# A change to a kernel

A Trainium2 kernel in Tile for eight cores. Each change is traced through the code before it is run; then its result is given, and at the end why.

## The inputs

From the reference program:

~~~python
D_MODEL = 2048
BATCH = 1
SEQ = 1024
DEPTH = 1
PLE_DIM = 256
ATTN_WIDTH = D_MODEL // 2
POOL_WIDTH = D_MODEL - ATTN_WIDTH
HEAD_DIM = 64
N_HEADS = ATTN_WIDTH // HEAD_DIM
N_KV_HEADS = max(1, N_HEADS // 8)
KV_GROUP = N_HEADS // N_KV_HEADS
WINDOW = 128
BLOCK = WINDOW
POOL_WINDOWS = (2, 4, 8, 16)
N_POOL_GROUPS = len(POOL_WINDOWS)
POOL_GROUP_DIM = POOL_WIDTH // N_POOL_GROUPS
REL_BUCKETS = 32
REL_MAX_DIST = 128
LN_EPS = 1e-5
DEEPNORM_ALPHA = (2.0 * DEPTH) ** 0.25
DEEPNORM_BETA = (8.0 * DEPTH) ** -0.25
Q_COLS = N_HEADS * HEAD_DIM
KV_COLS = N_KV_HEADS * HEAD_DIM
SPLIT_SIZES = (Q_COLS, KV_COLS, KV_COLS, ATTN_WIDTH, POOL_WIDTH, POOL_WIDTH)
SPLIT_POINTS = tuple(int(c) for c in np.cumsum(SPLIT_SIZES)[:-1])
IN_COLS = int(sum(SPLIT_SIZES))
kernel_name = "hymba_swa_sink_pool_deepnorm"
_drawn_inputs = setup_float32
def setup_float32(seed: int = 0) -> dict:
    key = jax.random.key(0)
    ks = jax.random.split(key, 14)
    f32 = jnp.float32
    x = jax.random.normal(ks[0], (BATCH, SEQ, D_MODEL), f32)
    p = jax.random.normal(ks[1], (DEPTH, BATCH, SEQ, PLE_DIM), f32)
    w_in = jax.random.normal(ks[2], (DEPTH, D_MODEL, IN_COLS), f32) * D_MODEL ** -0.5
    b_in = jax.random.normal(ks[3], (DEPTH, IN_COLS), f32) * 0.02
    w_out = jax.random.normal(ks[4], (DEPTH, D_MODEL, D_MODEL), f32) * (D_MODEL ** -0.5 * DEEPNORM_BETA)
    attn_sinks = jax.random.normal(ks[5], (DEPTH, N_HEADS), f32) * 0.5
    rel_bias = jax.random.normal(ks[6], (REL_BUCKETS, N_HEADS), f32) * 0.1
    w_pool = jax.random.normal(ks[7], (DEPTH, N_POOL_GROUPS, POOL_GROUP_DIM, POOL_GROUP_DIM), f32) * POOL_GROUP_DIM ** -0.5
    pool_scale = 1.0 + 0.1 * jax.random.normal(ks[8], (DEPTH, POOL_WIDTH), f32)
    w_ple = jax.random.normal(ks[9], (DEPTH, PLE_DIM, D_MODEL), f32) * PLE_DIM ** -0.5
    w_gate_ple = jax.random.normal(ks[10], (DEPTH, D_MODEL, D_MODEL), f32) * D_MODEL ** -0.5
    ln_gain = 1.0 + 0.02 * jax.random.normal(ks[11], (DEPTH, D_MODEL), f32)
    ln_bias = 0.02 * jax.random.normal(ks[12], (DEPTH, D_MODEL), f32)
    return {"x": x, "p": p, "w_in": w_in, "b_in": b_in, "w_out": w_out,
            "attn_sinks": attn_sinks, "rel_bias": rel_bias, "w_pool": w_pool,
            "pool_scale": pool_scale, "w_ple": w_ple, "w_gate_ple": w_gate_ple,
            "ln_gain": ln_gain, "ln_bias": ln_bias}
def setup_float32(seed=0):
    import zlib
    import numpy as np
    out = dict(_drawn_inputs(seed))
    spreads = {}
    factors = {'b_in': 8.0,
     'attn_sinks': 61.315,
     'rel_bias': 26.333,
     'pool_scale': 3.58,
     'ln_gain': 8.44,
     'ln_bias': 8.442}
    for name, (base, spread) in spreads.items():
        noise = np.random.default_rng([zlib.crc32(name.encode()), seed]).standard_normal(out[name].shape)
        drawn = base * np.exp(spread * noise) if base else spread * noise
        out[name] = __import__('jax').numpy.asarray(drawn.astype(out[name].dtype))
    for name, factor in factors.items():
        out[name] = (out[name] * factor).astype(out[name].dtype)
    return out
def setup_inputs():
    return {k: jnp.asarray(v).astype(jnp.bfloat16) for k, v in setup_float32(0).items()}
~~~

## The kernel

This version passes the check below.

~~~python
import numpy as np
import ml_dtypes
import concourse.bass as bass
import concourse.mybir as mybir
from concourse.libnrt import (
    PhysicalAddress,
    get_dma_mask_from_physical,
    logical_to_physical_core_id,
)
from concourse.kernels.custom_comms.operand import DstId, remote_transfer
BF = mybir.dt.bfloat16
F32 = mybir.dt.float32
ACT = mybir.ActivationFunctionType
ALU = mybir.AluOpType
AX = mybir.AxisListType
ALPHA = float(2.0**0.25)
NEG = -1e30
COL4 = ("core_b", "hbm")
OQ, OKV, OG, OU, OP = 0, 1024, 1280, 2304, 3328
C_A, C_A0, C_AP, C_AH, C_PEN, C_M, C_W = 0, 128, 256, 272, 288, 290, 418
def input_shard_spec():
    return {
        "x": (None, "core_a", None),
        "p": (None, None, "core_a", None),
        "w_out": (None, None, COL4),
        "w_gate_ple": (None, None, COL4),
        "w_ple": (None, None, COL4),
        "ln_gain": (None, COL4),
        "ln_bias": (None, COL4),
        "attn_sinks": (None, COL4),
        "rel_bias": (None, COL4),
        "w_pool": (None, COL4, None, None),
        "pool_scale": (None, COL4),
    }
def _constants():
    tab = np.zeros((8, 128, C_W), np.float32)
    t = np.arange(128)
    for pid in range(8):
        r, c = divmod(pid, 4)
        w = 2 ** (c + 1)
        lag = t[None, :] - t[:, None]
        inside = (lag >= 0) & (lag < w)
        eye = np.eye(128)
        main = inside / w - eye
        first = inside / np.minimum(t + 1, w)[None, :] - eye
        lagp = lag + 128
        prev = ((lagp >= 0) & (lagp < w)) / w
        tab[pid, :, C_A : C_A + 128] = main
        tab[pid, :, C_A0 : C_A0 + 128] = first if r == 0 else main
        tab[pid, :, C_AP : C_AP + 16] = prev[:, :16]
        tab[pid, :, C_AH : C_AH + 16] = prev[:, :16] * (r == 1)
        tab[pid, :, C_PEN] = NEG if r == 0 else 0.0
        tab[pid, :, C_M : C_M + 128] = lag >= 0
    return tab.astype(ml_dtypes.bfloat16)
def _onehot():
    d = np.arange(384) - 127
    ok = (d >= 0) & (d < 128)
    df = np.maximum(d, 1).astype(np.float32)
    large = 16 + (np.log(df / np.float32(16)) / np.float32(np.log(8.0)) * np.float32(16)).astype(np.int32)
    b = np.where(d < 16, np.maximum(d, 0), np.minimum(large, 31))
    oh = np.zeros((33, 384), np.float32)
    oh[np.where(ok, b, 32), np.arange(384)] = 1.0
    return oh.astype(ml_dtypes.bfloat16)
def _routes(arm, targets, most=16):
    src = int(arm) % 128
    first = arm.logical - arm.logical % 8
    free, per, res = 0xFFFF, min(most, 16 // len(targets)), []
    for t in targets:
        phys = logical_to_physical_core_id(first + t, arm.node_id_4, trn_type="TRN2")
        ok = get_dma_mask_from_physical(src, phys) & free
        mask = sum(1 << e for e in [e for e in range(16) if ok >> e & 1][:per])
        free &= ~mask
        pa = PhysicalAddress.from_phys(phys)
        res.append((t, DstId(rid=pa.rid, pnc=pa.pnc), mask))
    return res
def kernel(tc, ins, outs):
    nc = tc.nc
    out = outs[0]
    PE, V, S, G, SP = nc.tensor, nc.vector, nc.scalar, nc.gpsimd, nc.sync
    pid = nc.partition_id(
        [mybir.EngineType.DVE, mybir.EngineType.Activation, mybir.EngineType.Pool, mybir.EngineType.SP]
    )
    c4 = pid % 4
    r2 = pid // 4
    hk = c4 // 2
    sp_pid = SP.partition_id()
    x, p, w_in, b_in = ins["x"], ins["p"], ins["w_in"], ins["b_in"]
    cst_d = nc.inline_tensor(_constants(), name="core_tables")
    oh_d = nc.inline_tensor(_onehot(), name="bucket_onehot")
    l_d = nc.dram_tensor("hankel_lines", [4, 384], BF)
    with (
        tc.sbuf_pool(name="sb", bufs=1) as sb,
        tc.sbuf_pool(name="wk", bufs=2) as wk,
        tc.psum_pool(name="ps", bufs=1) as ps,
    ):
        def acc(name="acc"):
            return ps.tile([128, 512], F32, name=name, tag="acc", bufs=4)
        def tp(name="tp"):
            return ps.tile([128, 1024], BF, name=name, tag="tp", bufs=2)
        kv_all = sb.tile([128, 9, 256], BF, name="kv_all")
        uh_all = sb.tile([128, 8, 256], BF, name="uh_all")
        bT = sb.tile([128, 8, 512], BF, name="bT")
        aT = [sb.tile([128, 8, 256], BF, name=f"aT{h}") for h in range(2)]
        st_all = [sb.tile([128, 8, 12 if i > 2 else 6], F32, name=f"st_all{i}") for i in range(5)]
        obuf = [sb.tile([128, 2, 4, 512], BF, name=f"obuf{i}") for i in range(3)]
        obuf += [sb.tile([128, 2048], BF, name=f"obuf{i}") for i in (3, 4)]
        o34 = [sb.tile([128, 256], BF, name=f"o{i}") for i in (3, 4)]
        pT2 = sb.tile([128, 8, 128], BF, name="pT2")
        spare = sb.tile([128, 6, 2], BF, name="spare")
        V.memset(spare[:], 0.0)
        shared = [spare[:, 1:6, :], kv_all[:, 1:9, :], uh_all[96:128], bT[:]] + [t[:] for t in aT + st_all + obuf + [pT2]]
        with (
            tc.collective(replica_groups=[list(range(8))], shared_outs=shared, sems=22) as cc,
            tc.manual_schedule(),
        ):
            s_kv, s_uh, s_b, s_a0, s_a1 = cc.sems[:5]
            s_a = [s_a0, s_a1]
            s_st = cc.sems[5:10]
            s_o = [cc.sems[10 + 2 * i : 12 + 2 * i] for i in range(5)]
            s_p = cc.sems[21]
            s_l = cc.sems[20]
            ident_t = sb.tile([128, 128], BF, name="ident")
            ident = ident_t[:]
            V.memset(ident, 1.0)
            G.affine_select(
                out=ident, in_=ident, compare_op=ALU.is_equal, fill=0.0, base=0, pattern=[[-1, 128]], channel_multiplier=1
            )
            wz = sb.tile([128, 512], BF, name="wz", tag="t1")
            V.memset(wz[:], 0.0)
            warm = acc("warm")
            for _ in range(5):
                PE.matmul(warm[:], lhsT=wz[:, 0:128], rhs=wz[:], start=True, stop=True)
            xn = sb.tile([128, 4, 2048], BF, name="xn", tag="big")
            wkv = sb.tile([128, 16, 256], BF, name="wkv", tag="w1")
            wu = sb.tile([128, 16, 256], BF, name="wu", tag="w2")
            wgp = sb.tile([128, 16, 256], BF, name="wgp")
            wq = sb.tile([128, 16, 256], BF, name="wq")
            wg = sb.tile([128, 16, 256], BF, name="wg")
            xv = x[0].rearrange("(i p) d -> p i d", p=128)
            wv = w_in[0].rearrange("(k p) n -> p k n", p=128)
            def ld_w(eng, t, col, k0, k1):
                eng.dma_start(out=t[:, k0:k1, :], in_=wv[:, k0:k1, col])
            def ld_x(a0, a1, eng=SP):
                eng.dma_start(out=xn[:, :, a0:a1], in_=xv[:, :, a0:a1])
            ucol = bass.ds(c4 * 256 + OU, 256)
            ld_x(0, 256)
            ld_x(256, 512, S)
            ld_w(SP, wu, ucol, 0, 4)
            ld_x(512, 768)
            ld_x(768, 1024)
            ld_w(SP, wu, ucol, 4, 8)
            ld_x(1024, 1280)
            ld_x(1280, 1536)
            oh = sb.tile([128, 384], BF, name="oh")
            V.memset(oh[:], 0.0)
            SP.dma_start(out=oh[0:33], in_=oh_d[:, :])
            relb = sb.tile([128, 128], BF, name="relb")
            V.memset(relb[:], 0.0)
            V.memset(relb[32:33, 0:4], NEG)
            SP.dma_start(out=relb[0:32, 0:4], in_=ins["rel_bias"][:, :])
            ld_w(SP, wu, ucol, 8, 12)
            ld_x(1536, 1792)
            ld_x(1792, 2048)
            ld_w(SP, wkv, bass.ds(OKV, 256), 0, 8)
            ld_w(SP, wu, ucol, 12, 16)
            kvb = sb.tile([128, 256], BF, name="kvb")
            SP.dma_start(out=kvb[:], in_=b_in[0:1, OKV : OKV + 256].broadcast_to([128, 256]))
            ld_w(SP, wkv, bass.ds(OKV, 256), 8, 16)
            for k in (0, 8):
                ld_w(SP, wq, bass.ds(c4 * 256 + OQ, 256), k, k + 8)
            cst = sb.tile([128, C_W], BF, name="cst")
            SP.dma_start(out=cst[:], in_=cst_d[bass.ds(pid, 1)].rearrange("o p f -> (o p) f"))
            cols = sb.tile([128, 8], BF, name="cols")
            for n, off in ((0, OQ), (2, OG), (4, OP)):
                SP.dma_start(
                    out=cols[:, n : n + 2],
                    in_=b_in[0, bass.ds(c4 * 256 + off, 256)].rearrange("(j p) -> p j", p=128),
                )
            SP.dma_start(out=cols[:, 6:8], in_=ins["pool_scale"][0].rearrange("(j p) -> p j", p=128))
            sink = sb.tile([128, 4], BF, name="sink")
            SP.dma_start(out=sink[:], in_=ins["attn_sinks"][0:1, :].broadcast_to([128, 4]))
            V.memset(kv_all[:, 0, :], 0.0)
            mhalf = sb.tile([128, 1], F32, name="mhalf")
            V.memset(mhalf[:], -0.5)
            xT = sb.tile([128, 16, 512], BF, name="xT")
            xTo = sb.tile([128, 16, 128], BF, name="xTo", tag="t4")
            up = [acc("up0"), acc("up1")]
            def xpose(g):
                t = tp("xtp")
                for kk in range(2):
                    kd = 2 * g + kk
                    for i in range(4):
                        o = kk * 512 + i * 128
                        PE.transpose(t[:, o : o + 128], xn[:, i, kd * 128 : (kd + 1) * 128], ident)
                dst = xT[:, 2 * g : 2 * g + 2, :]
                src = t[:].rearrange("p (k t) -> p k t", k=2)
                if g % 2 == 0:
                    V.tensor_copy(out=dst, in_=src)
                else:
                    S.copy(out=dst, in_=src)
                G.tensor_copy(out=xTo[:, 2 * g : 2 * g + 2, :], in_=xT[:, 2 * g : 2 * g + 2, bass.ds(c4 * 128, 128)])
            def umm(g):
                for k in (2 * g, 2 * g + 1):
                    for i in range(4):
                        PE.matmul(
                            up[i // 2][:, (i % 2) * 256 : (i % 2) * 256 + 256],
                            lhsT=xT[:, k, i * 128 : (i + 1) * 128],
                            rhs=wu[:, k, :],
                            start=k == 0 and i % 2 == 0,
                            stop=k == 15,
                            skip_group_check=True,
                        )
            for g in range(8):
                xpose(g)
                if g > 0:
                    umm(g - 1)
                if g == 5:
                    lp = acc("lp")
                    PE.matmul(lp[:, 0:384], lhsT=relb[:], rhs=oh[:], start=True, stop=True)
                    ls = sb.tile([4, 384], BF, name="ls")
                    V.tensor_copy(out=ls[:], in_=lp[0:4, 0:384])
                    SP.dma_start(out=l_d[:, :], in_=ls[:])
                    bias = sb.tile([128, 4, 256], BF, name="bias")
                    l_ap = l_d[:, :]
                    SP.dma_start(
                        out=bias[:],
                        in_=bass.AP(tensor=l_ap.tensor, offset=l_ap.offset, ap=[[1, 128], [384, 4], [1, 256]]),
                    )
            kvp = acc("kvp")
            for k in range(16):
                if k == 8:
                    umm(7)
                PE.matmul(kvp[:, 0:256], lhsT=xTo[:, k, :], rhs=wkv[:, k, :], start=k == 0, stop=k == 15)
            kvo = sb.tile([128, 256], BF, name="kvo")
            V.tensor_add(out=kvo[:], in0=kvp[:, 0:256], in1=kvb[:])
            inc = cc.remote_dma_broadcast_einops(
                kv_all[:, 1:9, :], kvo[:], remote_sem=s_kv, repeat="R p f -> S p R f"
            )
            cc.wait_inc(s_kv, inc, acquire=[kv_all[:, 1:9, :]])
            u = sb.tile([128, 4, 256], BF, name="u")
            for h2 in (1, 0):
                S.copy(out=u[:, 2 * h2 : 2 * h2 + 2, :], in_=up[h2][:].rearrange("p (i n) -> p i n", i=2))
            inc = cc.remote_dma_broadcast_einops(
                uh_all[96:128], u[96:128, 3, :], remote_sem=s_uh, repeat="R p f -> S p R f"
            )
            cc.wait_inc(s_uh, inc, acquire=[uh_all[96:128]])
            gain = sb.tile([128, 512], BF, name="gain")
            G.dma_start(out=gain[:], in_=ins["ln_gain"][0:1, :].broadcast_to([128, 512]))
            lnb = sb.tile([128, 512], BF, name="lnb", tag="t1")
            G.dma_start(out=lnb[:], in_=ins["ln_bias"][0:1, :].broadcast_to([128, 512]))
            for k in (0, 8):
                ld_w(SP, wg, bass.ds(c4 * 256 + OG, 256), k, k + 8)
            wpool = sb.tile([128, 2, 256], BF, name="wpool")
            SP.dma_start(out=wpool[:], in_=ins["w_pool"][0, 0].rearrange("(k p) n -> p k n", p=128))
            for k in (0, 8):
                ld_w(SP, wgp, bass.ds(c4 * 256 + OP, 256), k, k + 8)
            wgate = sb.tile([128, 16, 512], BF, name="wgate", tag="big")
            woutb = sb.tile([128, 8, 512], BF, name="woutb", tag="w1")
            wouta = sb.tile([128, 8, 512], BF, name="wouta", tag="w2")
            wple = sb.tile([128, 2, 512], BF, name="wple")
            xr = sb.tile([128, 4, 512], BF, name="xr", tag="t4")
            wgv = ins["w_gate_ple"][0].rearrange("(k p) n -> p k n", p=128)
            wov = ins["w_out"][0].rearrange("(k p) n -> p k n", p=128)
            SP.dma_start(out=wple[:], in_=ins["w_ple"][0].rearrange("(k p) n -> p k n", p=128))
            pn = sb.tile([128, 256], BF, name="pn")
            SP.dma_start(out=pn[:], in_=p[0, 0, bass.ds(c4 * 128, 128), :])
            SP.dma_start(out=xr[:, 0:3], in_=xv[:, 0:3, bass.ds(c4 * 512, 512)])
            for hh in range(2):
                SP.dma_start(
                    out=xr[hh * 64 : hh * 64 + 64, 3, :].rearrange("p (x d) -> p x d", x=2),
                    in_=x[0, 384:512, bass.ds(c4 * 512 + hh * 256, 256)].rearrange("(x r) d -> r x d", x=2),
                )
            for k in (0, 8):
                SP.dma_start(out=wgate[:, k : k + 8, :], in_=wgv[:, k : k + 8, :])
            SP.dma_start(out=woutb[:], in_=wov[:, 8:16, :])
            SP.dma_start(out=wouta[:], in_=wov[:, 0:8, :])
            colf = sb.tile([128, 8], F32, name="colf")
            V.tensor_copy(out=colf[:], in_=cols[:])
            hcol = sb.tile([128, 8], F32, name="hcol")
            V.tensor_scalar_mul(out=hcol[:], in0=cols[:], scalar1=0.5)
            sinkf = sb.tile([128, 4], F32, name="sinkf")
            V.tensor_copy(out=sinkf[:], in_=sink[:])
            def proj(w, j, name):
                a = acc(name)
                for k in range(16):
                    PE.matmul(a[:], lhsT=w[:, k, j * 128 : (j + 1) * 128], rhs=xT[:, k, :], start=k == 0, stop=k == 15)
                return a
            def silu_a(a, n):
                th = wk.tile([128, 512], BF, name="th")
                S.activation(out=th[:], in_=a[:], func=ACT.Tanh, bias=hcol[:, n : n + 1], scale=0.5)
                hb = wk.tile([128, 512], F32, name="hb", tag="f512", bufs=3)
                S.activation(out=hb[:], in_=a[:], func=ACT.Identity, bias=hcol[:, n : n + 1], scale=0.5)
                return th, hb
            def silu_b(th, hb, dst):
                V.scalar_tensor_tensor(out=dst, in0=th[:], scalar=1.0, in1=hb[:], op0=ALU.add, op1=ALU.mult)
            qT = sb.tile([128, 2, 512], BF, name="qT")
            def qproj(j):
                a = proj(wq, j, "q")
                V.tensor_scalar(
                    out=qT[:, j, :], in0=a[:], scalar1=colf[:, j : j + 1], scalar2=0.125, op0=ALU.add, op1=ALU.mult
                )
            ksel = sb.tile([128, 5, 2, 64], BF, name="ksel")
            vsel = sb.tile([128, 5, 64], BF, name="vsel")
            for d in range(2):
                V.tensor_copy(out=ksel[:, :, d, :], in_=kv_all[:, bass.ds(r2 * 4, 5), bass.ds(hk * 64, 64)])
            V.tensor_copy(out=vsel[:], in_=kv_all[:, bass.ds(r2 * 4, 5), bass.ds(hk * 64 + 128, 64)])
            qproj(0)
            kT = sb.tile([128, 640], BF, name="kT")
            t = tp("ktp")
            for j in range(5):
                PE.transpose(t[:, j * 128 : (j + 1) * 128], ksel[:, j].rearrange("p a d -> p (a d)"), ident)
            V.tensor_copy(out=kT[:], in_=t[:, 0:640])
            bias0 = sb.tile([128, 4, 256], BF, name="bias0")
            V.tensor_copy(out=bias0[:, :, 0:128], in_=bias[:, :, 0:128])
            V.tensor_scalar(
                out=bias0[:, :, 128:256],
                in0=bias[:, :, 128:256],
                scalar1=cst[:, C_PEN : C_PEN + 1],
                scalar2=None,
                op0=ALU.add,
            )
            uh = sb.tile([128, 256], BF, name="uh")
            V.memset(uh[:], 0.0)
            V.tensor_copy(out=uh[96:128, :], in_=uh_all[96:128, bass.ds(c4, 1), :].rearrange("p o f -> p (o f)"))
            qproj(1)
            sg = sb.tile([128, 2, 512], BF, name="sg")
            sgp = sb.tile([128, 2, 512], BF, name="sgp")
            ao = [sb.tile([128, 2, 256], BF, name=f"ao{h}") for h in range(2)]
            prs = {}
            pTs = {}
            def scores(i):
                bb = bias0 if i == 0 else bias
                sc = [ps.tile([128, 2, 256], F32, name="sc", tag="sc", bufs=2) for _ in range(2)]
                for h in range(4):
                    lo = (h % 2) * 64
                    PE.matmul(
                        sc[h % 2][:, h // 2, :],
                        lhsT=qT[lo : lo + 64, h // 2, i * 128 : (i + 1) * 128],
                        rhs=kT[lo : lo + 64, i * 128 : i * 128 + 256],
                        start=True,
                        stop=True,
                    )
                ss = wk.tile([128, 4, 256], F32, name="ss")
                mx = wk.tile([128, 4], F32, name="mx")
                nm = wk.tile([128, 4], F32, name="nm")
                for h in range(4):
                    V.tensor_tensor_reduce(
                        out=ss[:, h, :],
                        in0=sc[h % 2][:, h // 2, :],
                        in1=bb[:, h, ::-1],
                        scale=1.0,
                        scalar=sinkf[:, h : h + 1],
                        op0=ALU.add,
                        op1=ALU.max,
                        accum_out=mx[:, h : h + 1],
                    )
                    if h % 2:
                        pair = slice(h - 1, h + 1)
                        V.tensor_scalar_mul(out=nm[:, pair], in0=mx[:, pair], scalar1=-1.0)
                        V.tensor_max(out=ss[:, pair, 0:128], in0=ss[:, pair, 0:128], in1=ss[:, pair, 128:256])
                prs[i] = ss, mx, nm
            def softmax(i):
                ss, mx, nm = prs[i]
                es = wk.tile([128, 4], F32, name="es")
                V.tensor_sub(out=es[:], in0=sinkf[:], in1=mx[:])
                den = wk.tile([128, 4], F32, name="den")
                pr = wk.tile([128, 4, 128], BF, name="pr")
                for h in range(4):
                    S.activation(
                        out=pr[:, h, :], in_=ss[:, h, 0:128], func=ACT.Exp, bias=nm[:, h : h + 1], accum_out=den[:, h : h + 1]
                    )
                S.activation(out=es[:], in_=es[:], func=ACT.Exp)
                prs[i] = (pr, den, es)
            def normal(i):
                pr, den, es = prs[i]
                V.tensor_add(out=den[:], in0=den[:], in1=es[:])
                rd = wk.tile([128, 4], F32, name="rd")
                V.reciprocal(out=rd[:], in_=den[:])
                for h in range(4):
                    V.tensor_scalar(
                        out=pr[:, h, :], in0=pr[:, h, :], scalar1=rd[:, h : h + 1], scalar2=None, op0=ALU.mult
                    )
                prs[i] = pr
            def step(i, w, j, n, dst, before=(), after=()):
                a = proj(w, j, "g")
                for f in before:
                    f()
                scores(i)
                t = silu_a(a, n)
                softmax(i)
                silu_b(*t, dst)
                for f in after:
                    f()
                normal(i)
            def transp(i):
                pc = prs[i]
                t = tp("ptp")
                for h in range(4):
                    PE.transpose(t[:, h * 128 : h * 128 + 128], pc[:, h, :], ident)
                pT = wk.tile([128, 3, 4, 128], BF, name="pT")
                S.copy(out=pT[:, 2], in_=t[:, 0:512].rearrange("p (h q) -> p h q", h=4))
                mask = cst[:, C_M : C_M + 128].rearrange("p (o q) -> p o q", o=1).broadcast_to([128, 4, 128])
                G.tensor_tensor(out=pT[:, 1], in0=pT[:, 2], in1=mask, op=ALU.mult)
                G.tensor_sub(out=pT[:, 0], in0=pT[:, 2], in1=pT[:, 1])
                pTs[i] = pT
            def pv(i):
                pT = pTs[i]
                av = acc("av")
                for h in range(4):
                    lo = (h % 2) * 64
                    for kk in range(2):
                        PE.matmul(
                            av[lo : lo + 64, (h // 2) * 128 : (h // 2) * 128 + 128],
                            lhsT=vsel[:, i + kk, :],
                            rhs=pT[:, kk, h, :],
                            start=kk == 0,
                            stop=kk == 1,
                        )
                V.tensor_tensor(
                    out=ao[i // 2][:, :, (i % 2) * 128 : (i % 2) * 128 + 128],
                    in0=av[:, 0:256].rearrange("p (j q) -> p j q", j=2),
                    in1=sg[:, :, i * 128 : (i + 1) * 128],
                    op=ALU.mult,
                )
            def gather(src, dst, sem):
                for arm in tc.SwitchCoreId([mybir.EngineType.Pool], n=256):
                    rk = arm.logical % 8
                    c = rk % 4
                    cc.remote_dma_fused(
                        [
                            remote_transfer(
                                dst_ids=[d],
                                dma_engine_mask=m,
                                remote_sem=sem.sem,
                                src=src[:],
                                dst=dst[:, 2 * c : 2 * c + 2, :],
                            )
                            for _, d, m in _routes(arm, range(rk - c, rk - c + 4))
                        ]
                    )
                cc.wait_inc(sem, 16, acquire=[dst[:]])
            res = sb.tile([128, 4, 512], F32, name="res")
            def rowmm(dst, terms, i):
                for n, (lhs, rhs) in enumerate(terms):
                    se = dict(start=n == 0, stop=n == len(terms) - 1)
                    if i < 3:
                        PE.matmul(dst[:], lhsT=lhs, rhs=rhs, **se)
                        continue
                    for hh in range(2):
                        PE.matmul(
                            dst[hh * 64 : hh * 64 + 64, 0:256], lhsT=lhs, rhs=rhs[:, hh * 256 : hh * 256 + 256], **se
                        )
            def rows(i):
                return slice(i * 128, i * 128 + 128) if i < 3 else slice(i * 64 + 192, i * 64 + 256)
            def width(i):
                return 512 if i < 3 else 256
            def cell(t, i):
                return t[:, i, :] if i < 3 else t[:, 3, i * 256 - 768 : i * 256 - 512]
            def gate(i):
                parts = gate_a(i)
                gate_b(i, *parts)
                gate_c(i, *parts)
            def gate_a(i):
                ts, w = rows(i), width(i)
                gp_ = acc("gate")
                rowmm(gp_, [(xT[:, k, ts], wgate[:, k, :]) for k in range(16)], i)
                pp = acc("ple")
                blk, t0 = ts.start // 128, ts.start % 128
                rowmm(pp, [(pT2[:, 2 * blk + k, t0 : t0 + ts.stop - ts.start], wple[:, k, :]) for k in range(2)], i)
                th = wk.tile([128, 512], F32, name="gth", tag="f512", bufs=3)[:, 0:w]
                S.activation(out=th, in_=gp_[:, 0:w], func=ACT.Tanh, scale=0.5)
                return th, pp[:, 0:w]
            def gate_b(i, th, pp):
                V.scalar_tensor_tensor(out=th, in0=th, scalar=1.0, in1=pp, op0=ALU.add, op1=ALU.mult)
            def gate_c(i, th, pp):
                V.scalar_tensor_tensor(out=cell(res, i), in0=cell(xr, i), scalar=ALPHA, in1=th, op0=ALU.mult, op1=ALU.add)
            step(0, wg, 0, 2, sg[:, 0, :])
            step(1, wg, 1, 3, sg[:, 1, :])
            pTo = sb.tile([128, 2, 128], BF, name="pTo")
            t = tp("petp")
            for k in range(2):
                PE.transpose(t[:, k * 128 : k * 128 + 128], pn[:, k * 128 : (k + 1) * 128], ident)
            S.mul(out=pTo[:], in_=t[:, 0:256].rearrange("p (k t) -> p k t", k=2), mul=0.5)
            gather(pTo, pT2, s_p)
            step(2, wgp, 0, 4, sgp[:, 0, :], [lambda: transp(0)])
            diff = sb.tile([128, 2, 512], BF, name="diff")
            def pool_diff():
                for ch in range(2):
                    dp = ps.tile([128, 512], F32, name="dp", tag="tp", bufs=2)
                    cs = slice(ch * 128, ch * 128 + 128)
                    for i in range(4):
                        o = i * 128
                        am = C_A0 if i == 0 else C_A
                        PE.matmul(dp[:, o : o + 128], lhsT=u[:, i, cs], rhs=cst[:, am : am + 128], start=True, stop=False)
                        ex = uh[:, cs] if i == 0 else u[:, i - 1, cs]
                        ea = C_AH if i == 0 else C_AP
                        PE.matmul(dp[:, o : o + 16], lhsT=ex, rhs=cst[:, ea : ea + 16], start=False, stop=True)
                    V.tensor_copy(out=diff[:, ch, :], in_=dp[:])
            step(3, wgp, 1, 5, sgp[:, 1, :], [lambda: transp(1), lambda: pv(0)], [pool_diff])
            gate(0)
            transp(2)
            pv(1)
            gather(ao[0], aT[0], s_a[0])
            bo = sb.tile([128, 2, 512], BF, name="bo")
            for j in range(2):
                mp = acc("mp")
                for ch in range(2):
                    PE.matmul(
                        mp[:], lhsT=wpool[:, ch, j * 128 : (j + 1) * 128], rhs=diff[:, ch, :], start=ch == 0, stop=ch == 1
                    )
                V.scalar_tensor_tensor(
                    out=bo[:, j, :], in0=mp[:], scalar=colf[:, 6 + j : 7 + j], in1=sgp[:, j, :], op0=ALU.mult, op1=ALU.mult
                )
            gather(bo, bT, s_b)
            gate(1)
            transp(3)
            gate(2)
            pv(2)
            pv(3)
            gather(ao[1], aT[1], s_a[1])
            gain3 = sb.tile([128, 256], BF, name="gain3")
            lnb3 = sb.tile([128, 256], BF, name="lnb3")
            for hh in range(2):
                q = slice(hh * 64, hh * 64 + 64)
                c = slice(hh * 256, hh * 256 + 256)
                V.tensor_copy(out=gain3[q], in_=gain[q, c])
                V.tensor_copy(out=lnb3[q], in_=lnb[q, c])
            ys = {}
            stats_done = {}
            def outproj(i):
                ts, w = rows(i), width(i)
                y = wk.tile([128, 512], F32, name="y")[:, 0:w]
                st = wk.tile([128, 6], F32, name="st")
                op_ = ps.tile([128, 512], F32, name="op", tag="sc", bufs=2)
                a1 = slice(ts.start % 256, ts.start % 256 + ts.stop - ts.start)
                rowmm(
                    op_,
                    [(bT[:, k, ts], woutb[:, k, :]) for k in range(8)]
                    + [(aT[ts.start // 256][:, k, a1], wouta[:, k, :]) for k in range(8)],
                    i,
                )
                V.tensor_add(out=y, in0=op_[:, 0:w], in1=cell(res, i))
                stats_done[i] = V.bn_stats(out=st[:, 0:6], in_=y)
                inc = cc.remote_dma_broadcast_einops(
                    st_all[i][:, :, 0:6], st[:], remote_sem=s_st[i], repeat="R p f -> S p R f"
                )
                for hh in range(2 if i > 2 else 0):
                    inc += cc.remote_dma_broadcast_einops(
                        st_all[i][64 - hh * 64 : 128 - hh * 64, :, 6:12],
                        st[hh * 64 : hh * 64 + 64, :],
                        remote_sem=s_st[i],
                        repeat="R p f -> S p R f",
                    )
                cc.wait_inc(s_st[i], inc, acquire=[st_all[i][:]])
                ys[i] = y
            zs = {}
            def norm(i):
                norm_a(i)
                norm_b(i)
            def norm_a(i):
                y, w = ys[i], width(i)
                n = 12 if i > 2 else 6
                ga, lb = (gain, lnb) if i < 3 else (gain3, lnb3)
                mv = wk.tile([128, 2], F32, name="mv")
                V.bn_aggr(out=mv[:], in_=st_all[i][:].rearrange("p c s -> p (c s)")[:, bass.ds(r2 * (4 * n), 4 * n)])
                ve = wk.tile([128, 1], F32, name="ve")
                V.tensor_scalar_add(out=ve[:], in0=mv[:, 1:2], scalar1=1e-5)
                rs = wk.tile([128, 1], F32, name="rs")
                G.tensor_tensor(out=rs[:], in0=ve[:], in1=mhalf[:], op=ALU.pow)
                z = wk.tile([128, 512], F32, name="z", tag="f512", bufs=3)[:, 0:w]
                V.scalar_tensor_tensor(out=z, in0=y, scalar=mv[:, 0:1], in1=ga[:], op0=ALU.subtract, op1=ALU.mult)
                zs[i] = z, rs, lb
            def norm_b(i):
                z, rs, lb = zs[i]
                o = obuf[i][:, 0, 0, :] if i < 3 else o34[i - 3][:]
                V.scalar_tensor_tensor(out=o, in0=z, scalar=rs[:], in1=lb[:], op0=ALU.mult, op1=ALU.add)
                for arm in tc.SwitchCoreId([mybir.EngineType.Pool], n=256):
                    rk = arm.logical % 8
                    r, c = divmod(rk, 4)
                    ((_, d, m),) = _routes(arm, [0], 8)
                    if i > 2:
                        q = slice(r * 64, r * 64 + 64)
                        engines = [e for e in range(16) if m >> e & 1]
                        moves = [
                            (
                                o[hh * 64 : hh * 64 + 64],
                                obuf[i][q, (c * 2 + hh) * 256 : (c * 2 + hh + 1) * 256],
                                sum(1 << e for e in engines[hh * 4 : hh * 4 + 4]),
                            )
                            for hh in range(2)
                        ]
                    elif rk:
                        moves = [(o, obuf[i][:, r, c, :], m)]
                    else:
                        moves = [(spare[:, 0, :], spare[:, 1 + i, :], m)]
                    cc.remote_dma_fused(
                        [
                            remote_transfer(dst_ids=[d], dma_engine_mask=mm, remote_sem=s_o[i][r].sem, src=src, dst=dst)
                            for src, dst, mm in moves
                        ],
                        local_sem=s_l,
                    )
                    if rk == 0:
                        got = [obuf[i][:, 0, 1:4, :], obuf[i][:, 1]] if i < 3 else [obuf[i][0:64, :], obuf[i][64:128, :]]
                        for r in range(2):
                            cc.wait_inc(s_o[i][r], 4 * 8, acquire=[got[r]])
            ov = out[0].rearrange("(r i p) d -> i r p d", r=2, p=128)
            def store(i, r, eng, rank, after=None):
                if i < 3:
                    dst, src = ov[i, r].rearrange("p (c d) -> p c d", c=4), obuf[i][:, r]
                else:
                    dst, src = ov[3, r, i * 64 - 192 : i * 64 - 128, :], obuf[i][r * 64 : r * 64 + 64, :]
                with tc.If(rank == 0):
                    ins_ = eng.dma_start(out=dst, in_=src)
                    if after is not None:
                        tc.add_manual_dep(
                            ins_.ins,
                            after.ins.name,
                            mybir.DependencyInfo(mybir.DependencyClass.Sync, mybir.DependencyReason.DATA),
                            reason="the last statistics go first",
                        )
            outproj(0)
            norm(0)
            store(0, 0, SP, sp_pid)
            store(0, 1, SP, sp_pid)
            outproj(1)
            norm(1)
            store(1, 0, SP, sp_pid)
            store(1, 1, SP, sp_pid)
            outproj(2)
            norm(2)
            store(2, 0, SP, sp_pid)
            store(2, 1, SP, sp_pid)
            gate(3)
            outproj(3)
            parts = gate_a(4)
            norm_a(3)
            gate_b(4, *parts)
            gate_c(4, *parts)
            norm_b(3)
            outproj(4)
            store(3, 0, SP, sp_pid, stats_done[4])
            store(3, 1, SP, sp_pid, stats_done[4])
            norm(4)
            store(4, 0, SP, sp_pid)
            store(4, 1, S, pid)
            sent = [t[:, 0, 0, :] for t in obuf[:3]] + [t[:] for t in o34]
            cc.wait_inc(s_l, 5 * 8, acquire_for_writing=sent, block_collective=True)
~~~

## The check

Each version is built for the chip and then run in the instruction-level simulator with its race detector on. The run must end, and the outputs must be finite and agree with the reference within bounds. A version can fail by a data race, a semaphore race, a deadlock, NaN or inf, wrong values, a read of memory that it has not written, or a refusal by the build. The simulator fills memory that was never written with NaN and refuses most reads of bytes that still belong to an earlier tile. Tile gives a tile its slot at its first write; tiles of one tag take their slots in the order in which the code first writes them, while other ready work may be reordered; a deadlock over slots is found when the kernel is built.

## Change 1, to the kernel above

~~~diff
--- before.py
+++ after.py
@@ -17,7 +17,8 @@
 NEG = -1e30
 COL4 = ("core_b", "hbm")
 OQ, OKV, OG, OU, OP = 0, 1024, 1280, 2304, 3328
-C_A, C_A0, C_AP, C_AH, C_PEN, C_M, C_W = 0, 128, 256, 272, 288, 290, 418
+C_PEN, C_M, C_W = 0, 2, 130
+F_STEP, F_INV, F_HALO, F_CORR, F_W = 0, 3, 4, 8, 24
 def input_shard_spec():
     return {
         "x": (None, "core_a", None),
@@ -34,24 +35,18 @@
     }
 def _constants():
     tab = np.zeros((8, 128, C_W), np.float32)
+    num = np.zeros((8, 128, F_W), np.float32)
     t = np.arange(128)
     for pid in range(8):
         r, c = divmod(pid, 4)
         w = 2 ** (c + 1)
-        lag = t[None, :] - t[:, None]
-        inside = (lag >= 0) & (lag < w)
-        eye = np.eye(128)
-        main = inside / w - eye
-        first = inside / np.minimum(t + 1, w)[None, :] - eye
-        lagp = lag + 128
-        prev = ((lagp >= 0) & (lagp < w)) / w
-        tab[pid, :, C_A : C_A + 128] = main
-        tab[pid, :, C_A0 : C_A0 + 128] = first if r == 0 else main
-        tab[pid, :, C_AP : C_AP + 16] = prev[:, :16]
-        tab[pid, :, C_AH : C_AH + 16] = prev[:, :16] * (r == 1)
         tab[pid, :, C_PEN] = NEG if r == 0 else 0.0
-        tab[pid, :, C_M : C_M + 128] = lag >= 0
-    return tab.astype(ml_dtypes.bfloat16)
+        tab[pid, :, C_M : C_M + 128] = t[None, :] >= t[:, None]
+        num[pid, :, F_STEP : F_STEP + 3] = [w >= 4, w >= 8, w >= 16]
+        num[pid, :, F_INV] = 1.0 / w
+        num[pid, :, F_HALO] = r == 1
+        num[pid, :, F_CORR : F_CORR + 16] = w / np.minimum(t[:16] + 1, w) if r == 0 else 1.0
+    return tab.astype(ml_dtypes.bfloat16), num
 def _onehot():
     d = np.arange(384) - 127
     ok = (d >= 0) & (d < 128)
@@ -85,7 +80,9 @@
     hk = c4 // 2
     sp_pid = SP.partition_id()
     x, p, w_in, b_in = ins["x"], ins["p"], ins["w_in"], ins["b_in"]
-    cst_d = nc.inline_tensor(_constants(), name="core_tables")
+    tab, num = _constants()
+    cst_d = nc.inline_tensor(tab, name="core_tables")
+    num_d = nc.inline_tensor(num, name="core_numbers")
     oh_d = nc.inline_tensor(_onehot(), name="bucket_onehot")
     l_d = nc.dram_tensor("hankel_lines", [4, 384], BF)
     with (
@@ -98,7 +95,7 @@
         def tp(name="tp"):
             return ps.tile([128, 1024], BF, name=name, tag="tp", bufs=2)
         kv_all = sb.tile([128, 9, 256], BF, name="kv_all")
-        uh_all = sb.tile([128, 8, 256], BF, name="uh_all")
+        uh_all = sb.tile([128, 8, 2, 16], F32, name="uh_all")
         bT = sb.tile([128, 8, 512], BF, name="bT")
         aT = [sb.tile([128, 8, 256], BF, name=f"aT{h}") for h in range(2)]
         st_all = [sb.tile([128, 8, 12 if i > 2 else 6], F32, name=f"st_all{i}") for i in range(5)]
@@ -108,7 +105,7 @@
         pT2 = sb.tile([128, 8, 128], BF, name="pT2")
         spare = sb.tile([128, 6, 2], BF, name="spare")
         V.memset(spare[:], 0.0)
-        shared = [spare[:, 1:6, :], kv_all[:, 1:9, :], uh_all[96:128], bT[:]] + [t[:] for t in aT + st_all + obuf + [pT2]]
+        shared = [spare[:, 1:6, :], kv_all[:, 1:9, :], uh_all[:], bT[:]] + [t[:] for t in aT + st_all + obuf + [pT2]]
         with (
             tc.collective(replica_groups=[list(range(8))], shared_outs=shared, sems=22) as cc,
             tc.manual_schedule(),
@@ -170,6 +167,8 @@
                 ld_w(SP, wq, bass.ds(c4 * 256 + OQ, 256), k, k + 8)
             cst = sb.tile([128, C_W], BF, name="cst")
             SP.dma_start(out=cst[:], in_=cst_d[bass.ds(pid, 1)].rearrange("o p f -> (o p) f"))
+            nums = sb.tile([128, F_W], F32, name="nums")
+            SP.dma_start(out=nums[:], in_=num_d[bass.ds(pid, 1)].rearrange("o p f -> (o p) f"))
             cols = sb.tile([128, 8], BF, name="cols")
             for n, off in ((0, OQ), (2, OG), (4, OP)):
                 SP.dma_start(
@@ -201,12 +200,12 @@
                 G.tensor_copy(out=xTo[:, 2 * g : 2 * g + 2, :], in_=xT[:, 2 * g : 2 * g + 2, bass.ds(c4 * 128, 128)])
             def umm(g):
                 for k in (2 * g, 2 * g + 1):
-                    for i in range(4):
+                    for j in range(2):
                         PE.matmul(
-                            up[i // 2][:, (i % 2) * 256 : (i % 2) * 256 + 256],
-                            lhsT=xT[:, k, i * 128 : (i + 1) * 128],
-                            rhs=wu[:, k, :],
-                            start=k == 0 and i % 2 == 0,
+                            up[j][:],
+                            lhsT=wu[:, k, j * 128 : (j + 1) * 128],
+                            rhs=xT[:, k, :],
+                            start=k == 0,
                             stop=k == 15,
                             skip_group_check=True,
                         )
@@ -237,13 +236,14 @@
                 kv_all[:, 1:9, :], kvo[:], remote_sem=s_kv, repeat="R p f -> S p R f"
             )
             cc.wait_inc(s_kv, inc, acquire=[kv_all[:, 1:9, :]])
-            u = sb.tile([128, 4, 256], BF, name="u")
-            for h2 in (1, 0):
-                S.copy(out=u[:, 2 * h2 : 2 * h2 + 2, :], in_=up[h2][:].rearrange("p (i n) -> p i n", i=2))
+            us = sb.tile([128, 2, 2, 528], F32, name="us", tag="t6")
+            u, sums = us[:, 0], us[:, 1]
+            for j in range(2):
+                S.copy(out=u[:, j, 16:528], in_=up[j][:])
             inc = cc.remote_dma_broadcast_einops(
-                uh_all[96:128], u[96:128, 3, :], remote_sem=s_uh, repeat="R p f -> S p R f"
+                uh_all[:], u[:, :, 512:528], remote_sem=s_uh, repeat="R p j t -> S p R j t"
             )
-            cc.wait_inc(s_uh, inc, acquire=[uh_all[96:128]])
+            cc.wait_inc(s_uh, inc, acquire=[uh_all[:]])
             gain = sb.tile([128, 512], BF, name="gain")
             G.dma_start(out=gain[:], in_=ins["ln_gain"][0:1, :].broadcast_to([128, 512]))
             lnb = sb.tile([128, 512], BF, name="lnb", tag="t1")
@@ -319,10 +319,41 @@
                 scalar2=None,
                 op0=ALU.add,
             )
-            uh = sb.tile([128, 256], BF, name="uh")
-            V.memset(uh[:], 0.0)
-            V.tensor_copy(out=uh[96:128, :], in_=uh_all[96:128, bass.ds(c4, 1), :].rearrange("p o f -> p (o f)"))
+            V.tensor_scalar(
+                out=u[:, :, 0:16],
+                in0=uh_all[:, bass.ds(c4, 1)].rearrange("p o j t -> p (o j) t"),
+                scalar1=nums[:, F_HALO : F_HALO + 1],
+                scalar2=None,
+                op0=ALU.mult,
+            )
+            V.tensor_add(out=sums[:, :, 1:528], in0=u[:, :, 1:528], in1=u[:, :, 0:527])
+            def widen(n):
+                k = 2 << n
+                V.scalar_tensor_tensor(
+                    out=sums[:, :, 2 * k - 1 : 528][:, :, ::-1],
+                    in0=sums[:, :, k - 1 : 528 - k][:, :, ::-1],
+                    scalar=nums[:, F_STEP + n : F_STEP + n + 1],
+                    in1=sums[:, :, 2 * k - 1 : 528][:, :, ::-1],
+                    op0=ALU.mult,
+                    op1=ALU.add,
+                )
+            widen(0)
             qproj(1)
+            widen(1)
+            widen(2)
+            for j in range(2):
+                V.tensor_tensor(
+                    out=sums[:, j, 16:32], in0=sums[:, j, 16:32], in1=nums[:, F_CORR : F_CORR + 16], op=ALU.mult
+                )
+            diff = sb.tile([128, 2, 512], BF, name="diff")
+            V.scalar_tensor_tensor(
+                out=diff[:],
+                in0=sums[:, :, 16:528],
+                scalar=nums[:, F_INV : F_INV + 1],
+                in1=u[:, :, 16:528],
+                op0=ALU.mult,
+                op1=ALU.subtract,
+            )
             sg = sb.tile([128, 2, 512], BF, name="sg")
             sgp = sb.tile([128, 2, 512], BF, name="sgp")
             ao = [sb.tile([128, 2, 256], BF, name=f"ao{h}") for h in range(2)]
@@ -439,7 +470,7 @@
                         ]
                     )
                 cc.wait_inc(sem, 16, acquire=[dst[:]])
-            res = sb.tile([128, 4, 512], F32, name="res")
+            res = sb.tile([128, 4, 512], F32, name="res", tag="t6")
             def rowmm(dst, terms, i):
                 for n, (lhs, rhs) in enumerate(terms):
                     se = dict(start=n == 0, stop=n == len(terms) - 1)
@@ -483,20 +514,7 @@
             S.mul(out=pTo[:], in_=t[:, 0:256].rearrange("p (k t) -> p k t", k=2), mul=0.5)
             gather(pTo, pT2, s_p)
             step(2, wgp, 0, 4, sgp[:, 0, :], [lambda: transp(0)])
-            diff = sb.tile([128, 2, 512], BF, name="diff")
-            def pool_diff():
-                for ch in range(2):
-                    dp = ps.tile([128, 512], F32, name="dp", tag="tp", bufs=2)
-                    cs = slice(ch * 128, ch * 128 + 128)
-                    for i in range(4):
-                        o = i * 128
-                        am = C_A0 if i == 0 else C_A
-                        PE.matmul(dp[:, o : o + 128], lhsT=u[:, i, cs], rhs=cst[:, am : am + 128], start=True, stop=False)
-                        ex = uh[:, cs] if i == 0 else u[:, i - 1, cs]
-                        ea = C_AH if i == 0 else C_AP
-                        PE.matmul(dp[:, o : o + 16], lhsT=ex, rhs=cst[:, ea : ea + 16], start=False, stop=True)
-                    V.tensor_copy(out=diff[:, ch, :], in_=dp[:])
-            step(3, wgp, 1, 5, sgp[:, 1, :], [lambda: transp(1), lambda: pv(0)], [pool_diff])
+            step(3, wgp, 1, 5, sgp[:, 1, :], [lambda: transp(1), lambda: pv(0)])
             gate(0)
             transp(2)
             pv(1)
~~~

### Trace

1. The hunks, in order.
 - Constants: `C_PEN, C_M, C_W = 0, 2, 130`, and new fp32 indices `F_STEP, F_INV, F_HALO, F_CORR, F_W = 0, 3, 4, 8, 24`.
 - `_constants` returns two tables; `num_d` is a second inline tensor.
 - `uh_all` becomes fp32 `[128, 8, 2, 16]`, and all of it is in `shared`.
 - `nums` `[128, 24]` is loaded from SP.
 - `umm` swaps operands; `up[j]` becomes channels by tokens.
 - `us` (fp32, tag `t6`) holds `u` and `sums`; the halo broadcast sends `u[:, :, 512:528]`.
 - New Vector work: halo scaling, a pair add, three `widen` calls, a correction, `diff`.
 - `res` joins tag `t6`; `pool_diff`, its `dp` PSUM tiles and `uh` go.

2. Constants. `t[None, :] >= t[:, None]` equals the old `lag >= 0`. The remaining users of `cst` are `C_PEN` and `C_M : C_M + 128`, and 2 + 128 = 130 fits. The highest index of `nums` is 8 + 16 = 24. No printed line uses a removed name: `C_A`, `C_A0`, `C_AP` and `C_AH` occurred only in `_constants` and `pool_diff`. `pid` is materialised for SP, so the dynamic load of `nums` has its register.

3. Space. `uh_all` goes from 4096 to 1024 bytes per partition. `u` (2048) and `uh` (512) go. `t6` is max(2·2·528·4 = 8448, 8192), 256 more than `res` alone. `cst` loses 576 and `nums` adds 96 before padding. The total falls. PSUM stays at acc 4 + tp 2 + sc 2 = 8 banks.

4. `umm`. `lhsT=wu[:, k, j*128:...]` is [128, 128] and `rhs=xT[:, k, :]` is [128, 512], so the output is 512 fp32, exactly one bank. At g=0, k=0, `start` is true once for each of `up[0]` and `up[1]`. The Trainium skill's PSUM page says a starting matmul clears the bits of its whole bank in the quadrants it writes; here each bank holds one group, so nothing else is cleared. A middle trip, k=7, accumulates in both; k=15 stops in `umm(7)`. `lp` and `kvp` are other `acc` tiles: warm, up0, up1, lp take the four slots and `kvp` takes the slot of the finished `warm`. `q` then takes the next freed one, which frees through the `up` or `lp` copies without needing `q`. No cycle of slots arises.

5. `us`. `S.copy(out=u[:, j, 16:528], in_=up[j][:])` moves 512 columns from PSUM to SBUF, both fp32. Channel j·128+p and token t land in partition p, column 16+t. Old `diff[:, ch, :]` was also channels by tokens, so `mp` keeps its meaning. Neither version adds a bias to u, and averaging weights that sum to one minus the identity cancel a constant anyway.

6. Halo broadcast. The source is [128, 2, 16], each destination slot of `uh_all` is [128, 2, 16] for rank R, and the pattern `"R p j t -> S p R j t"` matches both. Columns 512:528 are tokens 496..511 of this half. Is a source with a gap between the two j rows acceptable? The helper's body is not printed; partitions remain in dim 0, and later dims step inside the row, which the SBUF rule allows. The returned `inc` feeds the same `wait_inc`, so the semaphore value follows the helper's own count, and acquisition covers the whole of `uh_all`.

7. Halo read. `uh_all[:, bass.ds(c4, 1)]` is [128, 1, 2, 16]; merging `(o j)` is legal since o has step 32 = 2·16. For r=1, slot c4 is rank c4, the r=0 core of the same pool group. For r=0 it is the core's own tail multiplied by zero, finite. `u[:, :, 0:16]` is thus complete after the acquire. The acquire precedes it, as it did for the old `uh` copy, so the Vector queue waits on peers at the same place, and each peer sends without needing this wait.

8. Pair add. `sums[:, :, 1:528] = u[1:528] + u[0:527]`, 527 columns each; all 528 columns of `u` are written (0:16 and 16:528). Column 0 of `sums` stays unwritten. Does a later line read it? widen(0) has k=2: `in0` is columns 1..525, out is 3..527, 525 elements each. widen(1), k=4: 3..523 into 7..527, 521 each. widen(2), k=8: 7..519 into 15..527, 513 each. Then 16:528 is read. Column 0 is never touched.

9. In-place overlap. Does a widen read columns it has already rewritten? The order runs downward: for k=2, column 527 takes 525 first, and 525 is rewritten two elements later. At the end, column 3 takes column 1, unwritten by this call. Row j=1 begins 528 columns further and does not meet row 0. The danger on the Vector engine is the two-port mode that starts a second stream halfway; that mode is for one-tensor operations, while this instruction has two SBUF tensors in fp32, so it runs as one descending stream. Evaluating all inputs before writing gives the same answer. The existing `bb[:, h, ::-1]` shows the reversed slice on an input; on the output it is a step of -1, encoded in the same step field.

10. Values. After widen(n), valid windows start at columns 3, 7, 15, each below 16, so all 512 results are full windows. For w=2 the steps are 0,0,0; for w=4, 1,0,0; for w=16, 1,1,1. A zero step multiplies finite sums. The r=0 correction at t=0 is w/1, and times 1/w gives 1; at t=15 with w=16 it is 1. `diff` = sums/w − u, the old main matrix. The scalar operands are fp32 columns of `nums`, and no accumulator output exists.

11. Tag `t6`. `res` is first written in `gate_c(0)`. Readers of `us` are the Vector chain, ending at `diff`, and the broadcast. No later line reads `u`, since `pool_diff` is gone. The Vector reads precede in code. Is the outbound DMA read ordered before the reuse? `s_uh` counts arrivals here, not remote completion of this core's sends. Tile's release depends on every accessor, and the same helper's source `st` sits in `wk` with two slots and five uses: outproj(2) rewrites the slot sent by outproj(0). The tracking of that source by the helper is not printed. No circular slot wait arises: `res` waits for a send that needs nothing from `gate`.

12. Removed block. `pool_diff` left the `after` list of step 3; with `after=()` the loop runs zero times. `diff` is written before `step(0)`, well ahead of `mp`. The `tp` users `petp` and `ptp` lose two competitors only. All new Vector operands start at partition 0, so no quadrant mismatch occurs.

13. Weighing: no certain fault appears. The riskiest new access is the reuse of `us` by `res` while the halo send may still read, answered by the release on all accessors; second is the in-place `widen`, closed by the `[:, :, ::-1]` slices. A remaining doubt is the unseen einops helper with a four-name pattern and a strided source. The forecast is a pass.

Verdict before the run: it passes the check (chance of passing: 85 in 100).

### Result

The version passed the check.

## Why change 1 passed

A near version read memory that it had not written, or went out of bounds:

~~~text
concourse.bass_interp.WorkerFailure: Worker process crashed during simulation: 1 (exit code 1), 2 (exit code 1), 3 (exit code 1)
Worker 1 raised RuntimeError: Attempt to read data for sbuf tensor us_344 (id: 46) accessed memory that's partially uninitialized
(The other workers' errors are in this exception's `raised`, and on stderr.)
~~~

From that version to this one:

~~~diff
--- before.py
+++ after.py
@@ -331,8 +331,8 @@
                 k = 2 << n
                 V.scalar_tensor_tensor(
-                    out=sums[:, :, k:528][:, :, ::-1],
-                    in0=sums[:, :, 0 : 528 - k][:, :, ::-1],
+                    out=sums[:, :, 2 * k - 1 : 528][:, :, ::-1],
+                    in0=sums[:, :, k - 1 : 528 - k][:, :, ::-1],
                     scalar=nums[:, F_STEP + n : F_STEP + n + 1],
-                    in1=sums[:, :, k:528][:, :, ::-1],
+                    in1=sums[:, :, 2 * k - 1 : 528][:, :, ::-1],
                     op0=ALU.mult,
                     op1=ALU.add,
~~~

The easiest place to break is column 0 of `sums`. `V.tensor_add(out=sums[:, :, 1:528], ...)` is its first write and leaves column 0 unwritten, because a pair sum there would need a column before `u`.

The near version's `widen` read `in0=sums[:, :, 0 : 528 - k]`. At `widen(0)`, k=2, that is columns 0 to 525, so the read includes unwritten column 0. The message names tile `us_344` as partially uninitialized but no instruction; only the `widen` slices differ from the passing version, and `widen(0)` is the first call to read that column. Its `in1`, from column 2, was written.

The passing lines start at `k - 1` and `2 * k - 1`: columns 1, 3, 7 into 3, 7, 15 for k = 2, 4, 8. Each input start is the first column holding a full window of the previous width, and each output start the first for the doubled width. Nothing is lost: `diff` reads only `16:528`, and traced back from column 16 even the widest window needs no pair sum below column 2.

The reversed slices go from high columns to low, so each input column is read before its rewrite. The deciding rule, that an input read on the Vector engine must cover written bytes only, comes from the check's statement and the message.

The trace in hindsight. Step 8 decided it: it named column 0 as unwritten, asked who reads it, and ran all three calls with 525, 521 and 513 elements. Those counts recompute correctly, as do the byte totals of step 3 and the windows of step 10. One slip has no effect: the 24 that step 2 calls the highest index of `nums` is the exclusive end, and the last column is 23. 

Steps 6 and 11 rested on the unprinted broadcast helper: its four-name pattern with a strided source, and the order of the halo send before `res` reuses the bytes of `us`. The passing run settles both for the simulator, not for a chip. The parallel with `st` in step 11 was a reason by analogy.

To carry over. When a matrix product is replaced by shifted sums in a partly written buffer, list the first column each pass reads and compare it with the first column the earlier passes wrote, even where that column cannot reach the final result.
